# A change to a kernel

A Trainium2 kernel in raw Bass. Each change is traced through the code before it is run; then its result is given, and at the end why.

## The inputs

From the reference program:

~~~python
D_MODEL = 1024
BATCH = 1
SEQ = 256
DEPTH = 1
DEC_BATCH = 8
DEC_SEQ = 16
PAST_LEN = 256
CHUNK = 64
Q_BLOCK = 128
N_MEM = 256
H_MLA = 8
Q_LORA = 256
KV_LORA = 128
NOPE_DIM = 64
ROPE_DIM = 32
V_DIM = 64
ROPE_THETA = 10000.0
MLA_SCALE = (NOPE_DIM + ROPE_DIM) ** -0.5
H_FOX = 8
HD_FOX = 64
FOX_SCALE = HD_FOX ** -0.5
FORGET_BIAS_INIT = 3.0
H_MEM = 4
HD_MEM = 128
MEM_SCALE = HD_MEM ** -0.5
N_BRANCH = 3
N_EXPERTS = 64
TOP_K = 8
N_GROUPS = 8
TOPK_GROUPS = 4
D_EXPERT = 256
D_SHARED = 256
ROUTED_SCALE = 2.5
ALPHA = (2 * DEPTH) ** 0.25
BETA = (8 * DEPTH) ** -0.25
NORM_EPS = 1e-5
NEG_INF = -1e30
IN_WIDTHS = (Q_LORA, KV_LORA, ROPE_DIM, H_FOX * HD_FOX, H_FOX * HD_FOX, H_FOX * HD_FOX, H_FOX,
             H_MEM * HD_MEM, N_BRANCH * D_MODEL)
D_IN = sum(IN_WIDTHS)
kernel_name = "hybrid_mla_fox_memory_moe_stream_step"
~~~

The reference program's inputs, by name, type and shape:

~~~text
x_prompt: float32 [1, 256, 1024]
x_sample: float32 [8, 16, 1024]
mem_prompt: float32 [1, 256, 1024]
cache_mla_latent: float32 [1, 8, 256, 128]
cache_mla_krope: float32 [1, 8, 256, 32]
cache_fox_k: float32 [1, 8, 256, 8, 64]
cache_fox_v: float32 [1, 8, 256, 8, 64]
cache_fox_logf: float32 [1, 8, 256, 8]
cache_mem_k: float32 [1, 8, 256, 4, 128]
cache_mem_v: float32 [1, 8, 256, 4, 128]
ln1_g: float32 [1, 1024]
ln1_b: float32 [1, 1024]
w_in: float32 [1, 1024, 5544]
b_f: float32 [1, 8]
q_norm_g: float32 [1, 256]
w_q_up: float32 [1, 256, 768]
kv_norm_g: float32 [1, 128]
w_kv_up: float32 [1, 128, 1024]
w_mem_k: float32 [1, 1024, 512]
w_mem_v: float32 [1, 1024, 512]
w_br_mla: float32 [1, 512, 1024]
w_br_fox: float32 [1, 512, 1024]
w_br_mem: float32 [1, 512, 1024]
w_out: float32 [1, 1024, 1024]
ln2_g: float32 [1, 1024]
ln2_b: float32 [1, 1024]
w_router: float32 [1, 1024, 64]
router_bias: float32 [1, 64]
w_e_gate: float32 [1, 64, 1024, 256]
w_e_up: float32 [1, 64, 1024, 256]
w_e_down: float32 [1, 64, 256, 1024]
w_s_gate: float32 [1, 1024, 256]
w_s_up: float32 [1, 1024, 256]
w_s_down: float32 [1, 256, 1024]
~~~

## The kernel

This version passes the check below. Parts that the changes do not touch are left out, as marked.

~~~python
from contextlib import ExitStack
import numpy as np
import concourse.bass as bass
from concourse import mybir
F32 = mybir.dt.float32
BF16 = mybir.dt.bfloat16
I32 = mybir.dt.int32
ALU = mybir.AluOpType
ACT = mybir.ActivationFunctionType
AX = mybir.AxisListType.X
P = 128
D = 1024
KD = D // P
SEQ, NB, NQ, PAST, NMEM = 256, 8, 16, 256, 256
TT = 3
T = TT * P
# ... lines 17 to 22 left out
PAIRS = E // 2
# ... lines 24 to 53 left out
HEADS_TWO = [(name, m) for name in ("fk", "fq", "mq") for m in range(2)]
NH = len(HEADS_TWO)
LAT_PIECES = [(0, 1), (1, 2), (2, 4), (4, 6), (6, 8)]
GATES = 24
# ... lines 58 to 63 stand in the diff
    masks = c[0:8, NCST + T:NCST + T + NMASK]
    keys = np.zeros((8, T), np.float32)
    keys[0, 64:128] = keys[1, 192:256] = NEG
# ... lines 67 to 156 left out
    for cb in range(2):
# ... lines 158 to 162 left out
def plan():
    U = units()
# ... lines 165 to 188 left out
        st = pieces.pop(0)
# ... lines 190 to 197 left out
    for n in range(n_u + 4):
# ... lines 199 to 219 left out
        for _ in range(due - 1):
            gate_piece()
        if n >= 4 and U[n - 4][:2] == ("mla", "s"):
            s.append(("V", "ov", n - 4))
        elif n >= 4 and U[n - 4][1] == "s":
            s.append(("T", "o", n - 4))
    s += mixes
    mixes.clear()
    while pieces:
# ... lines 229 to 235 stand in the diff
            s.append(("ln1apply", j - 1))
        if j == TT - 1:
            s += [("T", "x1", 0, 0), ("T", "x1", 0, 1), ("outpiece",), ("T", "x1", 1, 0), ("T", "x1", 1, 1)]
        s.append(("V", "out", j, 1))
        s.append(("ln1stats", j))
    s += [("ln1apply", TT - 1), ("V", "rt", 0), ("shpiece", 0, 0, KD)]
    s += [("T", "x1", TT - 1, 0), ("T", "x1", TT - 1, 1), ("shpiece", 1, 0, 3), ("V", "rt", 1), ("V", "router")]
    s += [("P", "sh", 0), ("shpiece", 1, 3, KD), ("P", "sh", 1), ("shpiece", 2, 0, KD), ("route",), ("V", "pos"), ("P", "sh", 2)]
# ... lines 244 to 250 left out
def build(nc, a, outs):
    U = units()
    PLAN = plan()
    WU = w_units()
    NW = 4
    pos_in = {}
    count = {"P": 0, "S": 0, "T": 0, "V": 0, "W": 0}
    for st in PLAN:
        if st[0] in count:
            pos_in[st] = count[st[0]]
            count[st[0]] += 1
    def done_at(*st):
        return pos_in[st] + 1
    last_use = []
    names = ["lat", "fv", "fk", "fq", "mq", "mk", "mv"]
    for nme in names:
        lu = {"lat": ("P", "lat", 2), "fk": ("W", 1, 6), "fv": ("P", "fv", 2), "fq": ("W", 3, 6),
              "mq": ("W", 5, 6), "mk": ("P", "mk", 1), "mv": ("P", "mv", 1)}[nme]
        last_use += [lu, lu]
    for c in range(6):
# ... lines 271 to 277 stand in the diff
    PROJ_STORES = 10
    first_of = {"lat": 0, "fv": 2, "fk": 4, "fq": 6, "mq": 8, "mk": 10, "mv": 12, "g": 14, "br": 26, "out": 32, "s_gate": 36, "s_up": 37, "s_down": 38}
    with ExitStack() as ctx:
        def region(name, cols):
            return ctx.enter_context(nc.sbuf_tensor(name, [P, cols], F32))
        def sem(name):
            return ctx.enter_context(nc.semaphore(name))
        class Space:
            def __init__(self, reg, cols, at=0):
                self.reg, self.cols, self.at = reg, cols, at
            def take(self, *shape):
                n = int(np.prod(shape))
                v = self.reg[:, self.at:self.at + n]
                self.at += n
                assert self.at <= self.cols, (self.at, self.cols)
                if len(shape) == 2:
                    v = v.rearrange("p (a b) -> p a b", b=shape[1])
                if len(shape) == 3:
                    v = v.rearrange("p (a b c) -> p a b c", b=shape[1], c=shape[2])
                return v
# ... lines 298 to 301 left out
        xT = region("xT", 3072)[:, :].rearrange("p (k t) -> p k t", k=KD)
        R_O = region("branch_out", o_cols)
        R_Y = region("merge", y_cols)
        R_W = region("weight_ring", w_cols)
        R_A = region("arena", a_cols)
# ... lines 307 to 315 left out
        wring = R_W[:, :].rearrange("p (s k n) -> p s k n", s=NW, k=4)
        oT = R_O[:, :].rearrange("p (r k t) -> p r k t", r=3, k=4)
        A = Space(R_A, a_cols)
# ... lines 319 to 337 left out
        w_sum, w_less = A.take(4, P), A.take(4, P)
# ... lines 339 to 343 left out
        gate_two = [v[:, 0:2 * T].rearrange("p (r t) -> p r t", r=2) for v in (qn_all, lat_all)]
        x_mix = [x_sb.rearrange("p j d -> p (j d)")[:, n * 768:(n + 1) * 768].rearrange("p (k t) -> p k t", k=4) for n in range(4)]
# ... lines 346 to 358 left out
        fkTc, mkTc, fvc, mvc = ([] for _ in range(4))
# ... lines 360 to 389 left out
        mark_fr = M.at
        FR = M.take(T)
        FX = M.take(256)
        LH = M.take(256)
        qbd_mem = M.take(4, 32)
# ... lines 395 to 400 stand in the diff
        w_rt = R_O[:, 3072:3584].rearrange("p (k e) -> p k e", k=KD)
        rb_b = R_O[:, 4352:4416]
        sc, sel, masked, rep, mask, tmp3 = (N.take(TT, E) for _ in range(6))
# ... lines 404 to 450 left out
        gates_dram = nc.dram_tensor("gates", (TWO, P, 2 * T), F32, kind="Internal").ap()
# ... lines 452 to 456 left out
        done = {r: sem(f"{r}_done") for r in "PSTVW"}
        free = {r: sem(f"{r}_free") for r in "PSTV"}
        w_loaded = [sem(f"w_loaded{i}") for i in range(NW)]
# ... lines 460 to 476 left out
        stored = sem("stored")
# ... lines 478 to 505 left out
        x_mixed = sem("x_mixed")
        w_mixed = sem("w_mixed")
        w_copied = sem("w_copied")
# ... lines 509 to 514 stand in the diff
        count_ready = sem("count_ready")
        flag_ready = sem("flag_ready")
        hidden_ready = sem("hidden_ready")
# ... lines 518 to 566 left out
        def gate_buffer(n):
            return n if n < 4 else 4 + (n - 4) % KD
# ... lines 569 to 578 left out
        last_tiles = [ps["V"][0], ps["S"][1], ps["P"][0]]
        tiles = [ps["V"][0], ps["V"][1], ps["S"][1]]
        scaled = [R_A[:, j * D:(j + 1) * D] for j in range(TT)]
        squares = R_A[:, 6144:6144 + D]
        row_sum, neg_mean, square_sum = rt[:, 2, 0:6], rt[:, 2, 8:8 + TT], rt[:, 2, 16:16 + TT]
        def ln2_scale(eng, j):
            return eng.scalar_tensor_tensor(scaled[j], x_sb[:, j, :], neg_mean[:, j:j + 1], lngb[:, 0:D], ALU.add, ALU.mult)
        def ln2_shift(eng, j):
# ... lines 587 to 592 stand in the diff
            a, b = slice(m * P, (m + 1) * P), slice((m + 1) * P, (m + 2) * P)
            return s0[:, :, a], s1[:, :, a], s0[:, :, b], s1[:, :, b]
        def gate_bank(i, r):
            return ps["P"][(7 * i + r) % 2][:, 0:HALF]
        def loads_of(n):
            return sum(0 if WU[m][0] == "lat" else 16 for m in range(n + 1) if m % NW == n % NW)
        block = ctx.enter_context(nc.Block())
        def w_load(eng, n):
            name, k0, c0, w = WU[n] if len(WU[n]) == 4 else WU[n] + (0, 0, 0)
            if n >= NW:
                ring = last_use[n - NW][0]
                eng.wait_ge(done[ring], done_at(*last_use[n - NW]))
            s = n % NW
            if n >= first_of["s_gate"]:
                dst, src = ((sh_gate, rowblocks(a["w_s_gate"][0], 0, KD, 0, FE)), (sh_upw, rowblocks(a["w_s_up"][0], 0, KD, 0, FE)),
                            (sh_down, rowblocks(a["w_s_down"][0], 0, 2, 0, D)))[n - first_of["s_gate"]]
                eng.dma_start(dst, src).then_inc(w_loaded[s], 16)
                return
            eng.dma_start(wring[:, s, :, 0:w], rowblocks(d_of[name], k0, 4, c0, w)).then_inc(w_loaded[s], 16)
        @block.sync
        def _(sp):
# ... lines 614 to 653 left out
            for dst, at, n in ((krT[RD:MR, :], m0, T), (qcat.rearrange("p h c -> p (h c)")[RD:MR, :], m0 + T, H * 256),
                               (qrS.rearrange("p b c -> p (b c)")[RD:MR, :], m0 + T + H * 256, NB * P)):
                sp.dma_start(dst, a["consts"][0:8, at:at + n]).then_inc(masks_loaded, 16)
# ... lines 657 to 676 left out
            sp.wait_ge(stored, 16 * PROJ_STORES)
            sp.wait_ge(fk_stored, 32)
            sp.wait_ge(free["V"], done_at("V", "c", "p"))
# ... lines 680 to 683 left out
            for b in range(NB):
# ... lines 685 to 697 left out
                sp.dma_start(fkTc[b % 2], a["fox_k_t"][b]).then_inc(kcache["fk"][b % 2], 16)
# ... lines 699 to 703 left out
                sp.dma_start(mkTc[b % 2], a["mem_k_t"][b]).then_inc(kcache["mk"][b % 2], 16)
                if b >= 2:
                    wait_unit("mem", b - 2, "V")
                sp.dma_start(mvc[b % 2], a["cache_mem_v"][0, b].rearrange("(t p) h c -> p t (h c)", p=P)).then_inc(vcache["mv"][b % 2], 16)
# ... lines 708 to 723 stand in the diff
            sp.dma_start(x1_dram.rearrange("(j p) d -> p j d", p=P), x_sb).then_inc(x1_stored, 16)
            sp.dma_start(lngb[:, 0:D], a["ln2_g"].to_broadcast([P, D])).then_inc(ln2_loaded, 16)
# ... lines 726 to 751 left out
        def _(pool):
# ... lines 753 to 767 left out
            pool.wait_ge(free["P"], done_at("P", "fv", 2))
# ... lines 769 to 782 left out
            pool.wait_ge(free["P"], done_at("P", "mk", 1))
            pool.dma_start(flat_out("p_mem_k", 2), mk_tok).then_inc(stored, 16)
            pool.wait_ge(free["P"], done_at("P", "mv", 1))
# ... lines 786 to 791 stand in the diff
            pool.wait_ge(x1_stored, 16)
            pool.wait_ge(xg_cleared, 1)
# ... lines 794 to 823 left out
            for to in range(TABLES):
                pool.wait_ge(rows_stored[to], 16 * TOPK)
                pool.dma_start(raw[:, to, :], rows_dram[to].rearrange("(p s) c -> p (s c)", p=P)[:, 2 * LISTED:2 * STEPS]).then_inc(rows_loaded, 16)
# ... lines 827 to 844 left out
        def _(pe):
            mm = nc.tensor.matmul
            def bank(st):
                n = pos_in[st]
                if n >= 2:
                    pe.wait_ge(free[st[0]], n - 1)
                return ps[st[0]][n % 2]
            def w_wait(n):
                pe.wait_ge(w_loaded[n % NW], loads_of(n))
                return wring[:, n % NW]
            def tr(out, in_, n):
                return nc.tensor.transpose(out, in_, ident[0:n, 0:n])
            def tok_major(st, first, src, j, w):
                out = bank(st)
                for k in range(KD):
                    if k % 4 == 0:
                        slot = w_wait(first + k // 4)
# ... lines 862 to 906 left out
            def values(n):
                kind, g, i, q, rows, keys = U[n]
                pe.wait_ge(free["T"], done_at("T", "p", n))
                out = bank(("V", "o", n))
                pt = pT[n % 3]
                nk = keys // P
# ... lines 913 to 931 left out
                elif g == "p":
                    for t in range(nk):
                        last = mm(out[:, 0:P], mv_tok[:, t, i * P:(i + 1) * P], pt[:, t * P:(t + 1) * P],
                                  start=(t == 0), stop=(t == nk - 1))
                else:
                    pe.wait_ge(vcache["mv"][i % 2], 16 * (i // 2 + 1))
                    for t in range(nk):
                        for m in range(HM):
                            last = mm(out[m * 32:(m + 1) * 32, 0:P], pt[:, t * P + m * 32:t * P + (m + 1) * 32],
# ... lines 941 to 951 stand in the diff
                    else:
                        pe.wait_ge(w_read, 7 * i - 1)
# ... lines 954 to 965 stand in the diff
                    pe.wait_ge(w_read, 7 * i + 1)
                elif r == 4:
                    pe.wait_ge(w_read, 7 * i + 2)
                elif r == 5:
                    pe.wait_ge(w_read, 7 * i + 3)
# ... lines 971 to 978 stand in the diff
                pe.wait_ge(onehot_built, n + 1)
                for j in range(TT):
# ... lines 981 to 996 left out
                    mm(ps["S"][1][0:1, P + MORE:P + MORE + 1], cc("ones")[0:E, 0:1], chunks[0:E, :], start=True, stop=True).then_inc(chunks_done, 1)
            def out_products(st, k0, k1):
# ... lines 999 to 1005 stand in the diff
                if k1 == KD:
                    last.then_inc(done["V"], 1)
            def shared_products(m, first, k0=0, k1=KD):
                st = ("P", "sh", m)
# ... lines 1010 to 1016 stand in the diff
                    pe.wait_ge(free["T"], done_at("T", "x1", 2, 1))
                ts = slice(0, 256) if first else slice(256, T)
                wv = (sh_gate, sh_upw)[m // 2]
                for k in range(k0, k1):
                    last = mm(out[:, ts], wv[:, k, (m % 2) * P:(m % 2 + 1) * P], xT[:, k, ts], start=(k == 0), stop=(k == KD - 1))
                if not first:
                    last.then_inc(done["P"], 1)
            for st in PLAN:
                ring, key = st[0], st[1:]
                if ring == "T":
# ... lines 1027 to 1035 left out
                    elif key[0] == "mk":
                        j = key[1]
                        pe.wait_ge(free["P"], done_at("P", "mk", j))
# ... lines 1039 to 1041 left out
                    elif key[0] == "p":
                        n = key[1]
                        rows, nk = unit_stage(n)
# ... lines 1045 to 1048 left out
                    elif key[0] == "o":
                        pe.wait_ge(free["V"], done_at("V", "o", key[1]))
                        out = bank(st)
                        last = tr(out[:, 0:P], olat[key[1] % 2], P)
                    elif key[0] == "x1":
                        _, j, half = key
# ... lines 1055 to 1060 left out
                elif ring == "P":
# ... lines 1062 to 1084 left out
                    elif key[0] == "qn":
                        out = bank(st)
                        for k in range(2):
                            if key[1] == 0 and k == 0:
                                pe.wait_ge(w_read, 7 * NH)
                            last = mm(out[:, 0:T], w_q[:, k, key[1] * P:(key[1] + 1) * P], qnT[:, k, :], start=(k == 0), stop=(k == 1))
                        last.then_inc(done["P"], 1)
                    elif key[0] == "qa":
                        two = key[1]
                        pe.wait_ge(free["P"], done_at("P", "qn", two))
# ... lines 1095 to 1106 left out
                elif ring == "S":
                    n = key[0]
                    if n == 0:
# ... lines 1110 to 1112 left out
                        pe.wait_ge(free["P"], done_at("P", "qa", 3))
# ... lines 1114 to 1120 left out
                elif ring == "V":
# ... lines 1122 to 1137 left out
                    elif key[0] == "ov":
                        kind, g, i, q, rows, keys = U[key[1]]
                        pe.wait_ge(free["V"], done_at("V", "o", key[1]))
                        out = bank(st)
                        for h in range(H):
# ... lines 1143 to 1156 stand in the diff
                    elif key[0] == "rt":
                        ts = slice(256, T) if key[1] else slice(0, 256)
                        pe.wait_ge(free["T"], done_at("T", "x1", 1 + key[1], 1))
                        pe.wait_ge(router_loaded, 32)
                        out = bank(st)
                        for k in range(KD // 2):
# ... lines 1163 to 1165 left out
                    elif key[0] == "router":
                        out = bank(st)
                        for j in range(TT):
                            pe.wait_ge(free["V"], done_at("V", "rt", j // 2))
# ... lines 1170 to 1179 left out
                    elif key[0] == "shd":
                        _, j, half = key
                        w_wait(first_of["s_down"])
# ... lines 1183 to 1195 left out
                        last = nc.tensor.transpose(ps["T"][half][:, k * P:(k + 1) * P], xv[:, half * 4 + k, :], ident)
# ... lines 1197 to 1202 left out
            def step(n, q, loaded, quad=False, turned=None, listed=False, lists=LISTED):
                pe.wait_ge(xgT_ready, 2 * n + 2)
                for sems, w, bank, finished in ((gate_loaded, ew_gate, ps["P"][0], gate_done), (up_loaded2, ew_up, ps["P"][1], up_done)):
                    for c, at in loaded:
                        pe.wait_ge(sems[c], at)
# ... lines 1208 to 1216 left out
                    last = nc.tensor.transpose(ps["S"][0][:, m * P:(m + 1) * P], hid.rearrange("c (f m) -> c m f", m=2)[:, m, :], ident)
# ... lines 1218 to 1267 left out
            with pe.Else():
                turn(FIXED, FIXED % 2, FIXED // 2 + 1)
                with pe.Fori(0, (LAST - FIXED) // 2) as i:
                    for p in range(2):
                        at = 32 * (PAIRS // 2 + 2) + (i * 2 + p) * 32
# ... lines 1273 to 1275 left out
        def _(act):
            chain = [0]
            def link(ins):
                chain[0] += 1
                ins.then_inc(act_step, 1)
                act.wait_ge(act_step, chain[0])
            for i, (k0, k1) in enumerate(LAT_PIECES):
                act.dma_start(xT[:, k0:k1, :], a["x_t"][:, k0:k1, :]).then_inc(lat_loaded[i], 16)
            gates = {"made": 0, "stored": 0}
            def make_heads(i):
                name, two = HEADS_TWO[i]
                cells, ms = gate_two[i % 2], slice(2 * two, 2 * two + 2)
# ... lines 1288 to 1296 left out
            def make_gates(i):
                act.wait_ge(w_read, 7 * (NH + i) + 7)
                fn(gate_two[i % 2], gate_two[i % 2], ACT.Sigmoid).then_inc(gate_made, 1)
                gates["made"] += 1
            def store_gates():
                n = gates["stored"]
                if n < gates["made"]:
                    act.wait_ge(gate_made, n + 1)
                    act.dma_start(gates_dram[n], gate_two[n % 2].rearrange("p r t -> p (r t)")).then_inc(gates_stored, 16)
                    gates["stored"] += 1
            def load_gate(n):
                cb, br, m = MERGE[n]
                g = (br * 2 + cb) * 4 + m
                act.wait_ge(gates_stored, 16 * (g // 2 + 1))
                act.dma_start(egate[gate_buffer(n)], gates_dram[g // 2][:, g % 2 * T:(g % 2 + 1) * T]).then_inc(gates_loaded[gate_buffer(n)], 16)
            fn = nc.scalar.activation
            one = cc("ones")[:, 0:1]
            eps = cc("eps")
            for st in PLAN:
                ring, key = st[0], st[1:]
                if ring == "P":
# ... lines 1318 to 1323 left out
                    elif key[0] == "mk":
                        act.wait_ge(heads_made, NH)
# ... lines 1326 to 1347 left out
                    elif key[0] == "sh":
                        m = key[1]
                        if m < 2:
                            last = fn(sh_sil[:, m, :], src[:, 0:T], ACT.Silu)
                        else:
                            last = fn(sh_up[:, m - 2, :], src[:, 0:T], ACT.Copy)
                    last.then_inc(free["P"], 1)
# ... lines 1355 to 1361 stand in the diff
                            act.wait_ge(heads_made, i - 1)
                        if i == 0:
                            act.wait_ge(done["T"], done_at("T", "lat", TT - 1))
                        if g == 1:
                            act.wait_ge(done["T"], done_at("T", "mk", 1))
                            act.wait_ge(stored, 16 * PROJ_STORES)
                        act.wait_ge(done["W"], done_at(*st))
                        fn(gate_two[i % 2][:, 0, 0:HALF], gate_bank(i, r), ACT.Copy).then_inc(w_copied, 1)
                    elif r == 1 and g >= 1:
                        make_gates(g - 1)
                    elif r == 1 and i >= 1 and g < 0:
                        make_heads(i - 1)
                    elif r == 6 and g >= 0 and g % 2 and g // 2 + 2 < 6:
                        w_load(act, first_of["g"] + g + 3)
# ... lines 1376 to 1393 stand in the diff
                    link(fn(rst[:, 0:3], ssq[:, 0:3], ACT.Ln, bias=eps, scale=1.0 / QL))
                    link(fn(rst[:, 3:6], ssq[:, 3:6], ACT.Ln, bias=eps, scale=1.0 / KVL))
                    fn(rst[:, :], rst[:, :], ACT.Exp, scale=-0.5).then_inc(rstd_ready, 1)
                    act.wait_ge(nz_ready, 1)
                    link(fn(lft[:, 2, :], lft[:, 1, :], ACT.Exp))
                    fn(lft[:, 3, :], lft[:, 2, :], ACT.Ln, bias=one).then_inc(lse_ready, 1)
                elif ring == "S":
                    n = key[0]
                    rows, nk = unit_stage(n)
# ... lines 1403 to 1412 left out
                elif ring == "ln1stats":
                    j = key[0]
                    act.wait_ge(lnv_ready, j + 1)
                    fn(rst[:, j:j + 1], rt[:, 0, 2 * j + 1:2 * j + 2], ACT.Sqrt, bias=eps).then_inc(rstd1_ready, 1)
                elif st == ("V", "router"):
                    act.wait_ge(z_ready, 1)
                    fn(sel, sc, ACT.Exp, scale=-1.0).then_inc(ez_ready, 1)
            def pair(n, q):
                act.wait_ge(gate_done, n + 1)
                fn(sil, ps["P"][0][:, 0:256], ACT.Silu).then_inc(silu_ready, 1)
# ... lines 1423 to 1434 left out
            def last_squares():
                for j in range(TT):
                    act.wait_ge(mean_ready, j + 1)
                    fn(squares, x_sb[:, j, :], ACT.Square, bias=neg_mean[:, j:j + 1], accum_out=square_sum[:, j:j + 1]).then_inc(square_ready, 1)
                    act.wait_ge(square_ready, j + 1)
                    fn(rst[:, j:j + 1], square_sum[:, j:j + 1], ACT.Sqrt, bias=eps, scale=1.0 / D).then_inc(rstd1_ready, 1)
# ... lines 1441 to 1448 left out
        def _(dve):
            V = nc.vector
            steps = [0]
            def link(ins):
                steps[0] += 1
                ins.then_inc(dve_step, 1)
                dve.wait_ge(dve_step, steps[0])
# ... lines 1456 to 1463 left out
            def prep(n):
# ... lines 1465 to 1470 left out
                if g == "s" and kind == "fox":
                    dve.wait_ge(free["V"], done_at("V", "c", g))
# ... lines 1473 to 1476 left out
                    for half in range(2):
                        r = slice(half * 64, half * 64 + 64)
                        link(V.tensor_copy(qbd_fox[r, :, half * NQ:(half + 1) * NQ], fqS[r, :, ts]))
                if g == "s" and kind == "mem":
# ... lines 1481 to 1486 stand in the diff
                link(V.bn_stats(st6[:, 6:12], x_sb[:, j, 512:D]))
                V.bn_aggr(rt[:, 0, 2 * j:2 * j + 2], st6).then_inc(lnv_ready, 1)
            def norm_apply(j, base, ready):
                xv = x_sb[:, j, :]
                dve.wait_ge(lnv_ready, base + j + 1)
                link(V.scalar_tensor_tensor(xv, xv, rt[:, 0, 2 * j:2 * j + 1], lngb[:, 0:D], ALU.subtract, ALU.mult))
# ... lines 1493 to 1495 left out
            def route():
# ... lines 1497 to 1507 left out
                more = [masked[:, j, :].rearrange("p (i k) -> p i k", i=8) for j in range(TT)]
# ... lines 1509 to 1513 left out
                link(V.tensor_tensor(rep, rep, cc("before").unsqueeze(1).to_broadcast([P, TT, E]), ALU.mult))
# ... lines 1515 to 1577 left out
                    link(V.tensor_copy(counts[0:E], ps["S"][1][0:E, 0:1]))
# ... lines 1579 to 1582 left out
                    link(V.tensor_copy(first[0:E], ps["S"][1][0:E, 0:1]))
                    link(V.tensor_scalar(since[0:E], cc("iota", E), first[0:E], None, ALU.subtract))
                    link(V.tensor_scalar(begun[0:E], since[0:E], 0.0, None, ALU.is_ge))
                    link(V.tensor_scalar(far_base, ps["S"][1][:, P:P + E], float(CHUNK_CAP), float(-CAP - 1), ALU.mult, ALU.add))
                    V.scalar_tensor_tensor(is_in[0:E], since[0:E], chunks[0:E], begun[0:E], ALU.is_lt, ALU.mult).then_inc(begun_ready, 1)
                else:
                    V.tensor_copy(table[0:1, 0:MORE + 1], ps["S"][1][0:1, P:P + MORE + 1]).then_inc(flag_ready, 1)
# ... lines 1590 to 1613 left out
            for st in PLAN:
                ring, key = st[0], st[1:]
                if ring == "T":
# ... lines 1617 to 1619 left out
                    if key[0] == "x1":
                        _, j, half = key
# ... lines 1622 to 1638 left out
                    elif key[0] == "p":
                        n = key[1]
                        rows, nk = unit_stage(n)
# ... lines 1642 to 1681 left out
                elif ring == "kcat":
                    dve.wait_ge(free["T"], done_at("T", "lat", 1))
# ... lines 1684 to 1686 left out
                elif ring == "qrope":
                    dve.wait_ge(free["P"], done_at("P", "qr", 1))
# ... lines 1689 to 1696 left out
                elif ring == "inputs":
                    for loaded in lat_loaded:
                        dve.wait_ge(loaded, 32)
                    x_dif, x_all, x_end, x_low = x_mix
                    x11, x12, x21, x22 = (xT[:, k:k + 4, c:c + HALF] for k in (0, 4) for c in (0, HALF))
                    V.tensor_tensor(x_dif, x12, x11, ALU.subtract).then_inc(x_mixed, 1)
                    dve.wait_ge(x_mixed, 1)
                    V.tensor_tensor(x_all, x22, x_dif, ALU.subtract).then_inc(x_mixed, 1)
                    V.tensor_tensor(x_end, x22, x12, ALU.subtract).then_inc(x_mixed, 1)
                    dve.wait_ge(x_mixed, 3)
                    V.tensor_tensor(x_low, x21, x_all, ALU.subtract).then_inc(x_mixed, 1)
                elif ring == "weights":
                    i, m = key
                    a11, a12, a21, a22 = gate_weights(i)
                    if m == 0:
                        if i:
                            dve.wait_ge(done["W"], done_at("W", i - 1, 4))
                        for n in (0, 1):
                            at = first_slot(i) + n
                            dve.wait_ge(w_loaded[at % NW], loads_of(at))
                        V.tensor_tensor(w_sum, a21, a22, ALU.add).then_inc(w_mixed, 1)
                    elif m == 1:
                        dve.wait_ge(w_mixed, 4 * i + 1)
                        V.tensor_tensor(w_less, w_sum, a11, ALU.subtract).then_inc(w_mixed, 1)
                    elif m == 2:
                        dve.wait_ge(w_mixed, 4 * i + 1)
                        V.tensor_tensor(a21, a11, a21, ALU.subtract).then_inc(w_mixed, 1)
                    else:
                        dve.wait_ge(done["W"], done_at("W", i, 2))
                        dve.wait_ge(w_mixed, 4 * i + 3)
# ... lines 1727 to 1733 stand in the diff
                    dve.wait_ge(done["W"], done_at(*st))
                    out = gate_bank(i, r)
                    if r == 1:
                        dve.wait_ge(w_copied, i + 1)
                        V.tensor_tensor(c12, out, c11, ALU.add).then_inc(w_read, 1)
                    elif r == 2:
                        V.tensor_tensor(c11, out, c11, ALU.add).then_inc(w_read, 1)
                    elif r == 3:
                        dve.wait_ge(w_read, 7 * i + 1)
                        V.tensor_tensor(c21, out, c12, ALU.add).then_inc(w_read, 1)
                    elif r == 4:
                        dve.wait_ge(w_read, 7 * i + 3)
                        V.tensor_tensor(c22, out, c21, ALU.add).then_inc(w_read, 1)
                        V.tensor_tensor(c12, out, c12, ALU.add).then_inc(w_read, 1)
                    elif r == 5:
                        dve.wait_ge(w_read, 7 * i + 4)
                        V.tensor_tensor(c21, out, c21, ALU.add).then_inc(w_read, 1)
# ... lines 1751 to 1756 stand in the diff
                    dve.wait_ge(logf_loaded, 16)
                    old = lfc_raw.rearrange("p (b t) h -> p t b h", t=2)
# ... lines 1759 to 1764 left out
                elif ring == "S":
                    n = key[0]
                    rows, nk = unit_stage(n)
                    dve.wait_ge(done["S"], n + 1)
                    V.tensor_reduce(mx[0:rows, n:n + 1], ps["S"][n % 2][0:rows, 0:nk * P], AX, ALU.max, negate=True)\
                        .then_inc(max_ready, 1)
                elif ring == "norm":
                    n = key[0]
                    rows, nk = unit_stage(n)
                    dve.wait_ge(exp_ready, n + 1)
                    dve.sem_inc(free["S"], 1)
# ... lines 1776 to 1781 left out
                elif ring == "V":
# ... lines 1783 to 1796 left out
                    elif key[0] == "o":
# ... lines 1798 to 1802 left out
                        elif g == "p":
                            br, blkk = {"mla": (0, i // 2), "fox": (1, i // 2), "mem": (2, i)}[kind]
                            last = V.tensor_copy(oT[:, br, blkk, q * P:(q + 1) * P], src[:, 0:P])
                        else:
                            if kind == "mem":
                                dve.wait_ge(done["V"], done_at("V", "ov", key[1] - 2))
                            elif i > 0:
                                dve.wait_ge(done["T"], done_at("T", "o", key[1] - 2))
                            last = V.tensor_scalar(olat[key[1] % 2], src[:, 0:P], rs[:, key[1]:key[1] + 1], None, ALU.mult)
                    elif key[0] == "ov":
# ... lines 1813 to 1831 stand in the diff
                        cs = slice(half * 512, (half + 1) * 512)
                        last = V.scalar_tensor_tensor(x_sb[:, j, cs], x_sb[:, j, cs], ALPHA, src[:, :], ALU.mult, ALU.add)
                    elif key[0] == "rt":
                        ts = slice(256, T) if key[1] else slice(0, 256)
# ... lines 1836 to 1845 left out
                    elif key[0] == "shd":
                        _, j, half = key
# ... lines 1848 to 1850 left out
                    last.then_inc(free["V"], 1)
                    if key == ("router",):
                        dve.wait_ge(free["V"], done_at(*st))
                        dve.sem_inc(z_ready, 1)
                elif ring == "ln1stats":
                    dve.wait_ge(free["V"], done_at("V", "out", key[0], 1))
# ... lines 1857 to 1873 left out
                elif ring == "shact":
                    m = key[0]
                    dve.wait_ge(free["P"], done_at("P", "sh", 2 + m))
# ... lines 1877 to 1880 left out
                    V.tensor_copy(xgT[par][:, half * 4:half * 4 + 4, :], ps["T"][half][:, :].rearrange("p (k c) -> p k c", k=4)).then_inc(xgT_ready, 1)
# ... lines 1882 to 1904 left out
                V.tensor_tensor(hid, sil, ps["P"][1][:, 0:256], ALU.mult).then_inc(hid_ready, 1)
# ... lines 1906 to 1908 left out
                V.tensor_copy(hidT.rearrange("p m c -> p (m c)"), ps["S"][0][:, 0:256]).then_inc(hidT_ready, 1)
# ... lines 1910 to 2015 left out
~~~

## The check

Each version is built for the chip and then run in the instruction-level simulator with its race detector on. The run must end, and the outputs must be finite and agree with the reference within bounds. A version can fail by a data race, a semaphore race, a deadlock, NaN or inf, wrong values, a read of memory that it has not written, or a refusal by the build. The simulator fills memory that was never written with NaN and refuses most reads of bytes that still belong to an earlier tile.

## Change 1, to the kernel above

~~~diff
--- before.py
+++ after.py
@@ -58,6 +58,8 @@
 TWO = GATES // 2
 HALF = T // 2
 MERGE = [(cb, br, m) for cb in range(2) for br in range(3) for m in range(4)]
+JOIN = NH + TWO
+JOINS = GATES // 2
 def constants():
     c = np.zeros((P, NCST + T + NMASK + 2 * STEPS + 2 * T), np.float32)
     c[:, NCST:NCST + T] = np.arange(T)
@@ -229,7 +231,15 @@
         gate_piece()
         s += mixes
         mixes.clear()
-    s += [("V", "b", cb, br, m) for cb, br, m in MERGE]
+    at = max(i for i, st in enumerate(s) if st[:2] == ("V", "ov")) + 1
+    for m in range(4):
+        s.insert(at + 3 * m, ("mix", 0, m))
+    sums = [("mix", br, m) for br in (1, 2) for m in range(4)]
+    for u in range(JOINS):
+        for r in range(7):
+            s.append(("W", JOIN + u, r))
+            if r in (2, 4) and sums:
+                s.append(sums.pop(0))
     for j in range(TT):
         s.append(("V", "out", j, 0))
         if j:
@@ -271,7 +281,7 @@
         last_use += [("W", NH + 2 * c + 1, 6)] * 2
     for cb in range(2):
         for br in range(3):
-            last_use.append(("V", "b", cb, br, 3))
+            last_use.append(("W", JOIN + 2 * (cb * 3 + br) + 1, 6))
     last_use += [("V", "out", 2, 0), ("V", "out", 2, 0), ("V", "out", 2, 1), ("V", "out", 2, 1)]
     last_use += [("P", "sh", 1), ("P", "sh", 3), ("V", "shd", 2, 1)]
     assert len(last_use) == len(WU)
@@ -395,6 +405,9 @@
         mx = M.take(len(U))
         sm = M.take(len(U))
         rs = M.take(len(U))
+        joining = Space(R_A, 18432, 12288)
+        o_mix = [[joining.take(2, HALF) for _ in range(4)] for _ in range(3)]
+        join_two = [joining.take(2, T) for _ in range(2)]
         egate = [v.rearrange("p m c -> p (m c)")[:, i * 512:i * 512 + T] for v in (fkTc[0], mkTc[0]) for i in range(2)] + [xT[:, k, :] for k in range(KD)]
         yT = R_Y[:, :].rearrange("p (k t) -> p k t", k=KD)
         N = Space(R_Y, y_cols)
@@ -509,6 +522,9 @@
         heads_made = sem("heads_made")
         w_read = sem("w_read")
         gate_made = sem("gate_made")
+        o_mixed = sem("o_mixed")
+        gated = sem("gated")
+        merged = sem("merged")
         gates_loaded = [sem(f"gates_loaded{i}") for i in range(4 + KD)]
         ez_ready = sem("ez_ready")
         mask_ready = sem("mask_ready")
@@ -587,6 +603,29 @@
             return eng.scalar_tensor_tensor(x_sb[:, j, :], scaled[j], rst[:, j:j + 1], lngb[:, D:2 * D], ALU.mult, ALU.add)
         def first_slot(i):
             return first_of["g"] + (i - NH) // 2 * 2 if i >= NH else first_of[HEADS_TWO[i][0]]
+        def join_parts(u):
+            return u // 6, u % 6 // 2, u % 2 * 2
+        def join_weights(u):
+            cb, br, m = join_parts(u)
+            slot = wring[:, (first_of["br"] + cb * 3 + br) % NW]
+            a, b = slice(m * P, (m + 1) * P), slice((m + 1) * P, (m + 2) * P)
+            return slot[:, 0:2, a], slot[:, 2:4, a], slot[:, 0:2, b], slot[:, 2:4, b]
+        def join_sums(u):
+            k = slice(2 * (u % 2), 2 * (u % 2) + 2)
+            return w_sum[:, k, :], w_less[:, k, :]
+        def join_gates(u):
+            n = 2 * u
+            if n < 4:
+                return (fkTc[0], mkTc[0])[u].rearrange("p m c -> p (m c)").rearrange("p (r t) -> p r t", r=2)[:, :, 0:T]
+            k = (n - 4) % KD
+            return xT[:, k:k + 2, :]
+        def join_rows(u):
+            cb, br, m = join_parts(u)
+            return yT[:, cb * 4 + m:cb * 4 + m + 2, :]
+        def joined_at(cb, br, m):
+            return cb * 4 + (br - 1) * 2 + m // 2 + 1
+        def product_cells(i):
+            return join_two[(i - JOIN) % 2] if i >= JOIN else gate_two[i % 2]
         def gate_weights(i):
             n, m = first_slot(i), i % 2 * 2
             s0, s1 = wring[:, n % NW], wring[:, (n + 1) % NW]
@@ -708,16 +747,18 @@
             for n in range(first_of["br"], len(WU)):
                 w_load(sp, n)
                 if n == 36:
-                    sp.wait_ge(done["V"], done_at("V", "b", *MERGE[-1]))
+                    sp.wait_ge(done["W"], done_at("W", JOIN + JOINS - 1, 6))
                     sp.dma_start(w_rt, rowblocks(a["w_router"][0], 0, KD, 0, E)).then_inc(router_loaded, 16)
                     sp.dma_start(rb_b, a["router_bias"].to_broadcast([P, E])).then_inc(router_loaded, 16)
+                if n == 35:
+                    sp.wait_ge(merged, joined_at(1, 2, 2))
                 if n in (32, 35):
                     load_pair((32, 35).index(n), (32, 35).index(n), [2 * (32, 35).index(n), 2 * (32, 35).index(n) + 1])
                 if n == 29:
                     sp.wait_ge(done["W"], done_at("W", NH + TWO - 1, 6))
                     for j in range(TT):
                         sp.dma_start(x_sb[:, j, :], xs[j]).then_inc(x_loaded[j], 16)
-                    sp.wait_ge(done["V"], done_at("V", "b", 0, 0, 0))
+                    sp.wait_ge(done["W"], done_at("W", JOIN, 0))
                     sp.dma_start(lngb[:, 0:D], a["ln1_g"].to_broadcast([P, D])).then_inc(ln_loaded, 16)
                     sp.dma_start(lngb[:, D:2 * D], a["ln1_b"].to_broadcast([P, D])).then_inc(ln_loaded, 16)
             sp.wait_ge(x1_ready, TT)
@@ -786,6 +827,37 @@
             pool.dma_start(flat_out("p_mem_v", 2), mv_tok).then_inc(stored, 16)
             pool.wait_ge(stored, 16 * PROJ_STORES)
             pool.wait_ge(fk_stored, 32)
+            def sum_weights(u):
+                i = JOIN + u
+                a11, a12, a21, a22 = join_weights(u)
+                all_, less = join_sums(u)
+                n = first_of["br"] + u // 2
+                pool.wait_ge(w_loaded[n % NW], loads_of(n))
+                pool.wait_ge(done["W"], done_at("W", JOIN - 1 if u < 2 else i - 2, 4))
+                nc.gpsimd.tensor_tensor(all_, a21, a22, ALU.add).then_inc(w_mixed, 1)
+                pool.wait_ge(w_mixed, 4 * i + 1)
+                nc.gpsimd.tensor_tensor(less, all_, a11, ALU.subtract).then_inc(w_mixed, 1)
+                nc.gpsimd.tensor_tensor(a21, a11, a21, ALU.subtract).then_inc(w_mixed, 1)
+            def join(u):
+                cb, br, m = join_parts(u)
+                if br:
+                    pool.wait_ge(gated, u + 1)
+                    if br == 2:
+                        pool.wait_ge(merged, joined_at(cb, 1, m))
+                    nc.gpsimd.tensor_tensor(join_rows(u), join_rows(u), join_two[u % 2], ALU.add).then_inc(merged, 1)
+            pool.wait_ge(w_mixed, 4 * JOIN)
+            sum_weights(0)
+            for u in range(JOINS):
+                i = JOIN + u
+                a11, a12, a21, a22 = join_weights(u)
+                pool.wait_ge(done["W"], done_at("W", i, 2))
+                pool.wait_ge(w_mixed, 4 * i + 3)
+                nc.gpsimd.tensor_tensor(a12, a12, join_sums(u)[1], ALU.subtract).then_inc(w_mixed, 1)
+                if u + 1 < JOINS:
+                    sum_weights(u + 1)
+                if u:
+                    join(u - 1)
+            join(JOINS - 1)
             pool.wait_ge(done["V"], done_at("V", "out", TT - 1, 1))
             nc.gpsimd.memset(xg[0], 0.0).then_inc(xg_cleared, 1)
             nc.gpsimd.memset(back[1], 0.0).then_inc(back_ready, 1)
@@ -941,11 +1013,25 @@
                                       mvc[i % 2][:, t, m * P:(m + 1) * P], start=(t == 0), stop=(t == nk - 1))
                 last.then_inc(done["V"], 1)
             def gate_product(i, r):
-                a11, a12, a21, a22 = gate_weights(i)
-                x_dif, x_all, x_end, x_low = x_mix
-                w, x = ((a11, xT[:, 0:4, 0:HALF]), (w_less, x_all), (a12, xT[:, 4:KD, 0:HALF]), (a21, x_end),
-                        (w_sum, x_dif), (a22, x_low), (a12, xT[:, 4:KD, HALF:T]))[r]
-                if r == 0:
+                if i >= JOIN:
+                    u = i - JOIN
+                    br = join_parts(u)[1]
+                    a11, a12, a21, a22 = join_weights(u)
+                    all_, less = join_sums(u)
+                    x_dif, x_all, x_end, x_low = o_mix[br]
+                    x11, x21, x22 = oT[:, br, 0:2, 0:HALF], oT[:, br, 2:4, 0:HALF], oT[:, br, 2:4, HALF:T]
+                else:
+                    a11, a12, a21, a22 = gate_weights(i)
+                    all_, less = w_sum, w_less
+                    x_dif, x_all, x_end, x_low = x_mix
+                    x11, x21, x22 = xT[:, 0:4, 0:HALF], xT[:, 4:KD, 0:HALF], xT[:, 4:KD, HALF:T]
+                w, x = ((a11, x11), (less, x_all), (a12, x21), (a21, x_end), (all_, x_dif), (a22, x_low), (a12, x22))[r]
+                if r == 0 and i >= JOIN:
+                    w_wait(first_of["br"] + (i - JOIN) // 2)
+                    pe.wait_ge(w_read, 7 * i - 1)
+                    if i == JOIN:
+                        pe.wait_ge(free["T"], done_at("T", "o", len(U) - 1))
+                elif r == 0:
                     w_wait(first_slot(i))
                     if i == 0:
                         pe.wait_ge(free["P"], done_at("P", "vm", 1))
@@ -954,12 +1040,16 @@
                     if i == NH:
                         pe.wait_ge(free["P"], done_at("P", "qa", 3))
                 elif r == 1:
-                    pe.wait_ge(x_mixed, 4)
+                    if i >= JOIN:
+                        pe.wait_ge(o_mixed, 4 * (br + 1))
+                    else:
+                        pe.wait_ge(x_mixed, 4)
                     pe.wait_ge(w_mixed, 4 * i + 2)
                     if i:
                         pe.wait_ge(w_read, 7 * i)
                 elif r == 2:
-                    w_wait(first_slot(i) + 1)
+                    if i < JOIN:
+                        w_wait(first_slot(i) + 1)
                     pe.wait_ge(w_copied, i + 1)
                 elif r == 3:
                     pe.wait_ge(w_mixed, 4 * i + 3)
@@ -971,8 +1061,9 @@
                 else:
                     pe.wait_ge(w_mixed, 4 * i + 4)
                     pe.wait_ge(w_read, 7 * i + 5)
-                for k in range(4):
-                    last = mm(gate_bank(i, r), w[:, k, :], x[:, k, :], start=(k == 0), stop=(k == 3))
+                nk = 2 if i >= JOIN else 4
+                for k in range(nk):
+                    last = mm(gate_bank(i, r), w[:, k, :], x[:, k, :], start=(k == 0), stop=(k == nk - 1))
                 last.then_inc(done["W"], 1)
             def slot_tokens(n, par):
                 w = 6
@@ -999,7 +1090,7 @@
                 _, _, j, half = st
                 out = bank(st) if k0 == 0 else ps["V"][pos_in[st] % 2]
                 for k in range(k0, k1):
-                    pe.wait_ge(free["V"], done_at("V", "b", k // 4, 2, k % 4))
+                    pe.wait_ge(merged, joined_at(k // 4, 2, k % 4))
                     if k % 4 == 0:
                         slot = w_wait(first_of["out"] + half * 2 + k // 4)
                     last = mm(out[:, :], yT[:, k, j * P:(j + 1) * P], slot[:, k % 4, :], start=(k == 0), stop=(k == KD - 1))
@@ -1010,7 +1101,7 @@
                 out = bank(st) if first and k0 == 0 else ps["P"][pos_in[st] % 2]
                 if first:
                     if m == 0:
-                        pe.wait_ge(w_read, 7 * (NH + TWO))
+                        pe.wait_ge(w_read, 7 * (JOIN + JOINS))
                     w_wait(first_of["s_gate"] + m // 2)
                     pe.wait_ge(free["T"], done_at("T", "x1", 1, 1))
                 else:
@@ -1143,14 +1234,6 @@
                             h0 = (h % 2) * 64
                             last = mm(out[h0:h0 + 64, (h // 2) * NQ:(h // 2 + 1) * NQ], w_kv[:, 512 + h * 64:512 + (h + 1) * 64],
                                       olat[key[1] % 2][:, h * NQ:(h + 1) * NQ], start=True, stop=True)
-                        last.then_inc(done["V"], 1)
-                    elif key[0] == "b":
-                        _, cb, br, m = key
-                        pe.wait_ge(free["T"], done_at("T", "o", len(U) - 1))
-                        slot = w_wait(first_of["br"] + cb * 3 + br)
-                        out = bank(st)
-                        for k in range(4):
-                            last = mm(out[:, 0:T], slot[:, k, m * P:(m + 1) * P], oT[:, br, k, :], start=(k == 0), stop=(k == 3))
                         last.then_inc(done["V"], 1)
                     elif key[0] == "out":
                         out_products(st, 4 if key[1:] == (TT - 1, 1) else 0, KD)
@@ -1355,7 +1438,27 @@
                 elif ring == "W":
                     i, r = key
                     g = i - NH
-                    if r == 0:
+                    u = i - JOIN
+                    if u >= 0:
+                        if r == 0:
+                            if u >= 2:
+                                act.wait_ge(gated, u - 1)
+                                cb, br, m = join_parts(u - 2)
+                                if br:
+                                    act.wait_ge(merged, joined_at(cb, br, m))
+                            act.wait_ge(done["W"], done_at(*st))
+                            fn(product_cells(i)[:, 0, 0:HALF], gate_bank(i, r), ACT.Copy).then_inc(w_copied, 1)
+                            if u == 0:
+                                make_gates(TWO - 1)
+                                while gates["stored"] < gates["made"]:
+                                    store_gates()
+                                for n in range(4, 4 + KD):
+                                    load_gate(n)
+                        elif r == 1 and u >= 3 and 2 * u + 6 < GATES:
+                            act.wait_ge(gated, u)
+                            load_gate(2 * u + 6)
+                            load_gate(2 * u + 7)
+                    elif r == 0:
                         if g >= 2:
                             act.wait_ge(gates_stored, 16 * (g - 1))
                         elif i >= 2:
@@ -1376,18 +1479,6 @@
                         w_load(act, first_of["g"] + g + 4)
                 elif ring == "heads":
                     make_heads(key[0])
-                elif ring == "V" and key[0] == "b":
-                    n = MERGE.index(key[1:])
-                    if n == 0:
-                        make_gates(TWO - 1)
-                        while gates["stored"] < gates["made"]:
-                            store_gates()
-                        act.wait_ge(done["W"], done_at("W", NH + TWO - 1, 6))
-                        for i in range(4, 4 + KD):
-                            load_gate(i)
-                    if n >= 4 and n + KD < GATES:
-                        act.wait_ge(free["V"], done_at(*st))
-                        load_gate(n + KD)
                 elif ring == "rms":
                     act.wait_ge(cst_loaded, 16)
                     act.wait_ge(sq_ready, 1)
@@ -1481,6 +1572,12 @@
                     ts = slice(256 + NQ * i, 256 + NQ * (i + 1))
                     link(V.tensor_copy(qbd_mem[:, :, 0:NQ], mqT[:, :, ts]))
                 dve.sem_inc(prep_ready, 1)
+            def gate_rows(u):
+                for n in (2 * u, 2 * u + 1):
+                    dve.wait_ge(gates_loaded[gate_buffer(n)], 16 * (1 if n < 4 else (n - 4) // KD + 1))
+                dve.wait_ge(w_read, 7 * (JOIN + u) + 7)
+                to = join_rows(u) if join_parts(u)[1] == 0 else join_two[u % 2]
+                V.tensor_tensor(to, join_two[u % 2], join_gates(u), ALU.mult).then_inc(gated, 1)
             def norm_stats(j):
                 st6 = rt[:, 1, 16 * j:16 * j + 12]
                 link(V.bn_stats(st6[:, 0:6], x_sb[:, j, 0:512]))
@@ -1727,7 +1824,7 @@
                         V.tensor_tensor(a12, a12, w_less, ALU.subtract).then_inc(w_mixed, 1)
                 elif ring == "W":
                     i, r = key
-                    cells = gate_two[i % 2]
+                    cells = product_cells(i)
                     c11, c12, c21, c22 = (cells[:, n, c:c + HALF] for n in range(2) for c in (0, HALF))
                     if r == 0:
                         continue
@@ -1751,6 +1848,19 @@
                     else:
                         dve.wait_ge(w_read, 7 * i + 5)
                         V.tensor_tensor(c12, out, c12, ALU.add).then_inc(w_read, 1)
+                        if i >= JOIN:
+                            gate_rows(i - JOIN)
+                elif ring == "mix":
+                    br, m = key
+                    x_dif, x_all, x_end, x_low = o_mix[br]
+                    x11, x12, x21, x22 = (oT[:, br, k:k + 2, c:c + HALF] for k in (0, 2) for c in (0, HALF))
+                    to, more, less = ((x_dif, x12, x11), (x_all, x22, x_dif), (x_end, x22, x12), (x_low, x21, x_all))[m]
+                    if m == 0:
+                        ring, n = ("T", len(U) - 3 + br) if br else ("V", len(U) - 3)
+                        dve.wait_ge(free[ring], done_at("T", "o", n) if br else done_at("V", "ov", n))
+                    if m in (1, 3):
+                        dve.wait_ge(o_mixed, 4 * br + m)
+                    V.tensor_tensor(to, more, less, ALU.subtract).then_inc(o_mixed, 1)
                 elif ring == "prep":
                     prep(key[0])
                 elif ring == "fades":
@@ -1813,19 +1923,6 @@
                         kind, g, i, q, rows, keys = U[key[1]]
                         ts = slice(256 + NQ * i, 256 + NQ * (i + 1))
                         last = V.tensor_copy(oT[:, 0, :, ts], src[:, 0:64].rearrange("p (m c) -> p m c", m=4))
-                    elif key[0] == "b":
-                        _, cb, br, m = key
-                        n = MERGE.index(key[1:])
-                        dve.wait_ge(gates_loaded[gate_buffer(n)], 16 * (1 if n < 4 else (n - 4) // KD + 1))
-                        e = egate[gate_buffer(n)]
-                        yv = yT[:, cb * 4 + m, :]
-                        if br:
-                            dve.wait_ge(free["V"], done_at("V", "b", cb, br - 1, m))
-                        if br == 0:
-                            last = V.tensor_tensor(yv, src[:, 0:T], e, ALU.mult)
-                        else:
-                            link(V.tensor_tensor(e, src[:, 0:T], e, ALU.mult))
-                            last = V.tensor_tensor(yv, yv, e, ALU.add)
                     elif key[0] == "out":
                         _, j, half = key
                         dve.wait_ge(x_loaded[j], 16)
~~~

### Trace

1. The hunks, in order.
 - `JOIN` = 18 and `JOINS` = 12 are new.
 - The plan drops 24 `("V","b",…)` stages and gains 12 "mix" stages and 84 W stages.
 - `last_use` for the six br slots moves to W.
 - `o_mix` and `join_two` are views of R_A from 12288.
 - Semaphores `o_mixed`, `gated` and `merged` are new, with index helpers.
 - SP waits change at n = 29, 35 and 36.
 - Pool gains weight sums and joins.
 - PE's `gate_product` takes 2-block products; the waits of out and sh move.
 - ACT copies r = 0 and loads gates; its b block goes.
 - DVE gains `gate_rows` and "mix", and loses b.

2. Indices. For u = 0, 5, 11, `join_parts` gives (0,0,0), (0,2,2), (1,2,2). The slot is 26 + cb·3 + br, and `last_use` names W(18 + 2(cb·3+br) + 1, 6), which is the m = 2 unit of that slot. MERGE index 2u is cb·12 + br·4 + m, so gates 2u and 2u+1 match rows m and m+1. These agree.

3. Space. `joining` takes 12·384 = 4608 and 2·768 = 1536; 12288 + 6144 = 18432, exactly its limit. `join_two` has 2×384 cells and `o_mix` 2×192. The matmul moving operand is 192 wide with K = 128, and the output is one 768-byte run in a bank. That is legal.

4. Algebra. Do the seven products still form the block product? Weights a11, a12, a21, a22 come in the same order as in `gate_weights`; the sums are `all_` = a21+a22, `less` = all_−a11, a21 = a11−a21, a12 = a12−less, as in the DVE "weights" stage. The mix table gives x12−x11, x22−x_dif, x22−x12, x21−x_all, as "inputs" does. `nk` = 2 covers both blocks, with start at 0 and stop at 1. Same identity, so values hold.

5. `w_mixed`. DVE makes 4·18 = 72; Pool waits for `4 * JOIN` first, so the two engines' increments do not mix. For u = 0 Pool reaches 73, waits 73, then 74 and 75; after W(18,2) and 75 it makes 76. `sum_weights(1)` starts at 77. For u = 11, i = 29, the last is 120 = 4·29+4, awaited by r = 6. The Trainium skill warns that consecutive Pool instructions are no barrier between cores; here every operand keeps its own partitions, and each dependent pair has a wait on `w_mixed`.

6. Reuse of sums and slots. `sum_weights(u)` waits W(JOIN−1,4) for u < 2, otherwise W(i−2,4). That follows r = 1, the PE reader of `less`, and r = 4, the reader of `all_`; Pool's own reading of `less` for u−2 was counted in `w_mixed` before r = 6 and the later wait of `sum_weights(u-1)`. A slot reload waits r = 6 of its odd unit, which itself waited 4i+4, so Pool has finished there too.

7. PSUM banks. r = 0 at i ≥ 18 waits `w_read` 7i−1, the reading of r = 5 of unit i−1, which had the same bank (7i−2). r = 1 waits 7i and r = 2 waits `w_copied`. DVE makes 1+1+1+2+1+1 = 7 per unit. At i = 18 the r = 0 wait is 125, r = 1 is 126. The first shared product waits 7·30 = 210, all units. No collision arises.

8. oT readiness. The removed b stages waited on V banks too. Is the `ov` output still ordered? PE's r = 0 at 18 waits `free["T"]` for the last "o", whose transpose waited `free["V"]` of the last V "o", later than the last `ov`. The mem wait on `key[1] - 2` shows the tail order mla, fox, mem, so len−3, len−2, len−1 in "mix" are right. The dependent m = 1 and 3 wait `4*br+m` = 1, 3 / 5, 7 / 9, 11. PE's 4(br+1) covers all four. Closed by those waits.

9. Order of mixes. `s.insert(at + 3*m, …)` stays after the last `ov`; the eight others sit after r = 2 and 4 of units 18 to 21. Unit 20 is the first with br = 1: its r = 1 needs `o_mixed` 8. Mixes 1,0 to 1,3 fall in units 18 and 19, before it. Unit 22 needs 12; the last falls in unit 21. No cycle.

10. `join_two`. ACT at u waits `gated` ≥ u−1, and for br > 0 also `merged` of u−2, before it overwrites c11; DVE's later cells follow through `w_copied`. Pool's `join(u-2)` runs in iteration u−1 after `sum_weights(u)`, whose needs are W(i−2,4) and a slot load. Slot 30 (u = 8) needs W(19,6); SP's waits at 29 need W(17,6) and W(18,0). All lie earlier, so no deadlock.

11. `merged`. `joined_at` gives 1 to 8 in join order: (0,1,0) = 1, (0,2,2) = 4, (1,2,2) = 8. br = 2 waits its br = 1 sum; br = 0 rows were written at `gated` u−1, covered by u+1. Out waits, for k = 0 and 7, 3 and 8. Right rows.

12. Gates. At u = 0 ACT stores all, then loads n = 4 to 11 into xT. The removed W(17,6) wait is replaced by W(18,0), later on PE. For u = 3 to 8, `gated` ≥ u precedes loads 2u+6 and 2u+7 (12 to 23); n = 12 replaces n = 4 of unit 2, done at `gated` 3. `gate_rows` waits 16 or 32 or 48 accordingly: n = 20 gives 16·3. Matches.

13. Arena lifetimes. `o_mix` of branch 0 is written while the last fox and mem units run, and `w_sum` and `w_less`, also arena views, now live until unit 29, though SP's first `load_pair` at n = 32 waits only W(23,6). Does either overlap? The takes before `w_sum` and the expert-buffer offsets are left out, so no overlap can be shown. The second pair at n = 35 waits `merged` 8, which ends `join_two` and the sums.

14. R_O. `w_rt` and `rb_b` overwrite oT after W(29,6); mix reads precede through `o_mixed`. Closed.

15. Weighing: every printed count, bank and index closes. The riskiest new access is the use of arena 12288 to 18432 and the longer life of `w_sum`; for the printed part `sp.wait_ge(merged, joined_at(1, 2, 2))` closes the second pair, while the rest of the layout is not printed. The forecast is a pass, with a data race there as the main alternative.

Verdict before the run: it passes the check (chance of passing: 68 in 100).

### Result

The version passed the check. It also gave the right result on a Trainium2 chip.

## Why change 1 passed

A near version failed with a data race:

~~~text
RaceCondition: Single-core race (core 0)
READ(branch_out) without proper synchronization with prior op WRITE(branch_out) which is DVE instruction #616, but this READ is only synchronized with DVE instructions through #610.
Prior Instruction I-9002 : DVE TensorCopy wait:S[V_done]>=57 out=[dt.float32@branch_out_set+368:[[4608, 128], [384, 4], [1, 16]]] in=[dt.float32@ps_V0_set:[[512, 128], [1, 64]]]  update:S[V_free]++1
Current Instruction I-9003 : DVE TensorTensor out=[dt.float32@arena_set+12288:[[24704, 128], [1, 384]]] in=[dt.float32@branch_out_set+192:[[4608, 128], [384, 2], [1, 192]], dt.float32@branch_out_set:[[4608, 128], [384, 2], [1, 192]]] op=AluOpType.subtract  update:S[o_mixed]++1
~~~

From that version to this one:

~~~diff
--- before.py
+++ after.py
@@ -1856,4 +1856,7 @@
                     x11, x12, x21, x22 = (oT[:, br, k:k + 2, c:c + HALF] for k in (0, 2) for c in (0, HALF))
                     to, more, less = ((x_dif, x12, x11), (x_all, x22, x_dif), (x_end, x22, x12), (x_low, x21, x_all))[m]
+                    if m == 0:
+                        ring, n = ("T", len(U) - 3 + br) if br else ("V", len(U) - 3)
+                        dve.wait_ge(free[ring], done_at("T", "o", n) if br else done_at("V", "ov", n))
                     if m in (1, 3):
                         dve.wait_ge(o_mixed, 4 * br + m)
~~~

The easiest place to break is the seam between the last "ov" stage and the first mix. `at = max(...) + 1` and `s.insert(at + 3 * m, ("mix", 0, m))` put `("mix", 0, 0)` directly behind the copy into `oT[:, 0, :, ts]`. Both run on DVE, and the mix reads what the copy has just written.

The near version's message names this pair. TensorCopy writes branch_out from +368, which is 256 + 16·7, in rows of 384. TensorTensor reads +192 for 192 columns, so columns 368 to 383 are shared. The read was ordered only through DVE #610, while the writer is #616.

The lines that differ are the `m == 0` wait. For `br` 0 it is `free["V"]` at `done_at("V", "ov", len(U) - 3)`, the copy's own `update:S[V_free]++1`. For branches 1 and 2 it is `free["T"]` of the last two "o" stages. Later mixes of a branch stand behind that wait on the same queue.

The rule comes from the message and also from the Trainium skill's VectorE page: the DRAIN does not make a same-engine read-after-write safe. What the near version does on a chip is not run.

The trace in hindsight. The forecast was right. 

Step 8 comes nearest to the deciding place. It checks the indices ("len−3, len−2, len−1") that the `m == 0` wait uses, yet never quotes that wait or asks whether DVE queue order is enough between the copy and the mix. It closes with the `o_mixed` waits of m = 1 and 3 and with PE's count, which do not order m = 0 behind the copy. Step 15 ranks the arena views as riskiest.

Step 13 rested on left-out layout. The passing run settles its doubt about the first `load_pair`, for the simulator. The chip's right result agrees.

To carry over. When a change adds a Vector stage directly behind another Vector stage that writes its input, look for a wait that covers the writer, or an explicit drain, between them. Queue order alone does not order the read.
